# A change to a kernel

A Trainium2 kernel in raw Bass. Each change is traced through the code before it is run; then its result is given, and at the end why.

## The inputs

From the reference program:

~~~python
D_MODEL = 1024
BATCH = 1
SEQ = 1024
DEPTH = 2
GRID_W = 64
CTX_LEN = 256
N_HEADS = 8
N_KV_HEADS = 2
HEAD_DIM = 64
GROUP = N_HEADS // N_KV_HEADS
ATTN_W = N_HEADS * HEAD_DIM
KV_W = N_KV_HEADS * HEAD_DIM
SHORT_W = 512
SHORT_K = 3
CONF_W = 512
CONF_K = 31
N_BRANCH = 3
Q_BLOCK = 128
ROPE_THETA = 10000.0
RMS_EPS = 1e-6
LN_EPS = 1e-5
SPLIT_SIZES = (ATTN_W, KV_W, KV_W, ATTN_W,
               SHORT_W, SHORT_W, SHORT_W, SHORT_W,
               CONF_W, CONF_W, CONF_W,
               N_BRANCH * D_MODEL)
D_IN = sum(SPLIT_SIZES)
K_LO = ATTN_W
V_HI = ATTN_W + 2 * KV_W
kernel_name = "hybrid_gqa_shortconv_conformer_dit_block"
_drawn_inputs = setup_inputs
def setup_inputs(seed: int = 0) -> dict:
    key = jax.random.key(seed)
    ks = jax.random.split(key, 24)
    f32 = jnp.float32
    beta = (8.0 * DEPTH) ** -0.25
    def nrm(k, shape, scale):
        return jax.random.normal(k, shape, f32) * scale
    return {
        "x": nrm(ks[0], (BATCH, SEQ, D_MODEL), 1.0),
        "c": nrm(ks[1], (BATCH, D_MODEL), 1.0),
        "ctx": nrm(ks[2], (BATCH, CTX_LEN, D_MODEL), 1.0),
        "c_ctx": nrm(ks[3], (D_MODEL,), 1.0),
        "w_mod": nrm(ks[4], (DEPTH, D_MODEL, 3 * D_MODEL), D_MODEL ** -0.5),
        "b_mod": nrm(ks[5], (DEPTH, 3 * D_MODEL), 0.02),
        "w_in": nrm(ks[6], (DEPTH, D_MODEL, D_IN), D_MODEL ** -0.5),
        "q_gain": 1.0 + nrm(ks[7], (DEPTH, HEAD_DIM), 0.02),
        "k_gain": 1.0 + nrm(ks[8], (DEPTH, HEAD_DIM), 0.02),
        "w_proj_attn": nrm(ks[9], (DEPTH, ATTN_W, D_MODEL), beta * ATTN_W ** -0.5),
        "w_short_conv": nrm(ks[10], (DEPTH, SHORT_K, SHORT_W), SHORT_K ** -0.5),
        "w_proj_short": nrm(ks[11], (DEPTH, SHORT_W, D_MODEL), beta * SHORT_W ** -0.5),
        "w_conf_dw": nrm(ks[12], (DEPTH, CONF_K, CONF_W), CONF_K ** -0.5),
        "b_conf_dw": nrm(ks[13], (DEPTH, CONF_W), 0.02),
        "conf_ln_g": 1.0 + nrm(ks[14], (DEPTH, CONF_W), 0.02),
        "conf_ln_b": nrm(ks[15], (DEPTH, CONF_W), 0.02),
        "w_proj_conf": nrm(ks[16], (DEPTH, CONF_W, D_MODEL), beta * CONF_W ** -0.5),
        "b_proj_conf": nrm(ks[17], (DEPTH, D_MODEL), 0.02),
        "w_out": nrm(ks[18], (DEPTH, D_MODEL, D_MODEL), beta * D_MODEL ** -0.5),
        "post_ln_g": 1.0 + nrm(ks[19], (DEPTH, D_MODEL), 0.02),
        "post_ln_b": nrm(ks[20], (DEPTH, D_MODEL), 0.02),
    }
def setup_inputs(seed=0):
    import zlib
    import numpy as np
    out = dict(_drawn_inputs(seed))
    spreads = {}
    factors = {'ctx': 8.0,
     'c_ctx': 6.027,
     'b_mod': 6.147,
     'q_gain': 8.0,
     'k_gain': 8.0,
     'b_conf_dw': 8.0,
     'conf_ln_g': 58.661,
     'conf_ln_b': 53.441,
     'b_proj_conf': 35.364}
    for name, (base, spread) in spreads.items():
        noise = np.random.default_rng([zlib.crc32(name.encode()), seed]).standard_normal(out[name].shape)
        drawn = base * np.exp(spread * noise) if base else spread * noise
        out[name] = __import__('jax').numpy.asarray(drawn.astype(out[name].dtype))
    for name, factor in factors.items():
        out[name] = (out[name] * factor).astype(out[name].dtype)
    return out
~~~

## The kernel

This version passes the check below. Parts that the changes do not touch are left out, as marked.

~~~python
from contextlib import ExitStack
import numpy as np
import concourse.bass as bass
from concourse import mybir
F32 = mybir.dt.float32
F32R = mybir.dt.float32r
ACT = mybir.ActivationFunctionType
ALU = mybir.AluOpType
AX_X = mybir.AxisListType.X
P = 128
D = 1024
KD = D // P
LAT, CTX = 1024, 256
TALL = LAT + CTX
NTOK = TALL // P
DEPTH = 2
GRID_W = 64
HD = 64
# ... lines 19 to 26 left out
EW = 1296
# ... lines 28 to 57 left out
PT0 = (1024, 3072)
# ... lines 59 to 77 left out
def pieces(l, op):
    n = sum(len(op_cols(a, b)) for a in range(DEPTH) for b in range(N_OPS) if (a, b) < (l, op))
    return [(n + i, c, m) for i, (c, m) in enumerate(op_cols(l, op))]
# ... lines 81 to 101 left out
def chunks_until(n):
# ... lines 103 to 105 left out
    return chunk_base(l) + sum(g <= i - I_G for g, _, _ in gate_chunks(l))
def att_units(l):
    u = [(t, g, 0, NTOK) for t in range(LAT // P) for g in range(NKV)]
    if TL[l] > LAT:
        u += [(t, g, LAT // P, CTX // P) for t in range(LAT // P, NTOK) for g in range(NKV)]
    return u
def unit_base(l):
# ... lines 113 to 120 stand in the diff
    return (kt // 2,) if kt % 2 == 0 and kt < 8 else ()
def exps_at(nk, kt):
    if nk == 2:
        return (0, 1, 2, 3) if kt == 0 else ()
# ... lines 125 to 127 left out
def with_bank(l, un, h):
    return h | 1 if un > 0 and att_units(l)[un - 1][3] == 2 else h
def steps_of(l):
    return [(un, kt) for un, u in enumerate(att_units(l)) for kt in range(u[3])]
# ... lines 132 to 135 left out
def pt_table():
    out, n = {}, [0, 0]
    def put(key, bank):
        out[key] = (bank, n[bank])
        n[bank] += 1
    for l in range(DEPTH):
        U = att_units(l)
# ... lines 143 to 152 stand in the diff
SLICE_CTX = (12, 22)
def fill_table(l):
    points = [(("a", i), n) for i, n in enumerate((32, 32, 12, 20))] + [(("p", i), 24) for i in range(4)]
    for un, kt in steps_of(l):
        points.append(((un, kt), SLICE_LAT[l][kt] if att_units(l)[un][3] > 2 else SLICE_CTX[kt]))
    points.append((("e", 0), 24))
    cols = [m for _, _, m in gate_chunks(l) for _ in range(24)]
    out, at, used, want = {}, 0, 0, 0
# ... lines 161 to 178 left out
        self.eng, self.sem, self.n = eng, sem, 0
# ... lines 180 to 183 left out
def build(nc, hT_in, cvec, wmod, w8, w4, vecs, gains, rope, ident_in, outT):
    with ExitStack() as ctx:
        def sem(name):
            return ctx.enter_context(nc.semaphore(name))
# ... lines 188 to 192 left out
        def at(name, shape, dt, offset):
            return nc.alloc_sbuf_tensor_at(name, shape, dt, offset=offset)
# ... lines 195 to 197 left out
        rE = region(6 * EW * 4)
# ... lines 199 to 203 left out
        ACC = [at(f"ACC{l}", [P, KD, t], F32, rU) for l, t in enumerate(TL)]
        Mh = [at(f"Mh{l}", [P, KD, t], F32R, rU) for l, t in enumerate(TL)]
        YAh = [at(f"YAh{l}", [P, KW, t], F32R, rU + HALF) for l, t in enumerate(TL)]
        YAl = [at(f"YAl{l}", [P, KW, t], F32R, rU + HALF + KW * t * 4) for l, t in enumerate(TL)]
        Ml = [at(f"Ml{l}", [P, KD, t], F32R, rU + HALF) for l, t in enumerate(TL)]
# ... lines 209 to 221 left out
        qo = at("qo", [P, NTOK, W3], F32, rX)
        cosT = [at("cosT0", [P, TALL], F32, rX), at("cosT1", [P, TALL], F32, rE + 2 * EW * 4)]
        sinT = [at("sinT0", [P, TALL], F32, rX + B5), at("sinT1", [P, TALL], F32, rE + 3 * EW * 4)]
        kT = at("kT", [P, NKV, TALL], F32R, rX + 20480)
        Vt = at("Vt", [P, NTOK, NKV, P], F32R, rX + 30720)
        hc = at("hc", [P, KW, HCW], F32, rX)
        cv = at("cv", [P, KW, TALL], F32, rX + 21248)
        Z = [at("Z0", [P, KD, GRP], F32, rX), at("Z1", [P, KD, TALL - GRP], F32, rX + KD * GRP * 4)]
# ... lines 230 to 238 stand in the diff
        modrow = at("modrow", [P, 512], F32, rY + 8 * 4096)
        modrowA = at("modrowA", [P, 512], F32, rE + 3 * EW * 4)
        wraw = [at(f"wraw{i}", [P, D], F32, rW + i * 4096) for i in range(2)]
# ... lines 242 to 244 left out
        okh = [at(f"okh{i}", [P, D], F32R, o) for i, o in enumerate(keep)]
        okl = [at(f"okl{i}", [P, D], F32R, o + 4096) for i, o in enumerate(keep)]
# ... lines 247 to 260 left out
        ident = small("ident", [P, P])
# ... lines 262 to 276 left out
        PS = ctx.enter_context(nc.psum_tensor("PS", [P, 4096], F32))
# ... lines 278 to 281 left out
        def tbank(f, n):
            return PS[:, TB[f % 2]:TB[f % 2] + n]
        def slot(par, T):
            return PS[:, SLOT[par]:SLOT[par] + T]
# ... lines 286 to 296 left out
        wsplit = [sem(f"w_split{i}") for i in range(2)]
# ... lines 298 to 322 left out
        s_rstd = sem("rstd")
        s_kd = sem("k_roped")
        s_vhi = sem("v_hi")
# ... lines 326 to 332 stand in the diff
        s_s = sem("scores")
        s_nm = sem("neg_max")
        s_exp = sem("exp_done")
# ... lines 336 to 375 left out
        def _(sp):
            def load(n):
# ... lines 378 to 381 left out
                elif i < 0:
# ... lines 383 to 385 left out
                if n >= 2:
                    sp.wait_ge(wsplit[n % 2], n // 2 * 2)
                sp.dma_start(wraw[n % 2][:, :w], src).then_inc(wland[n % 2], 16)
            sp.dma_start(craw[:], cvec).then_inc(s_c, 16)
            sp.dma_start(ident[:], ident_in).then_inc(s_c, 16)
# ... lines 391 to 400 left out
            for l in range(DEPTH):
# ... lines 402 to 448 left out
                for q in range(N_G):
# ... lines 450 to 453 left out
                    elif q > 1:
# ... lines 455 to 463 left out
                for g in range(2):
                    c0, w = group(l, g)
                    for j in range(KD):
# ... lines 467 to 470 left out
                        elif g == 0:
                            sp.wait_ge(s_gp, N_G * (l + 1) - 1 + j)
                        sp.dma_start(e[2 + j % 2][:, c0:c0 + w], src[j][:, c0:c0 + w]).then_inc(s_hin[j], 16)
                if l + 1 < DEPTH:
                    for n in range(j0 + NJ, J0[l + 1] + 2):
                        load(n)
# ... lines 477 to 483 stand in the diff
                pool.wait_ge(wland[par], nh * 16 + 16)
                if l == DEPTH - 1 and i >= I_OUT:
                    wait_job(pool, J0[l] + (I_M if i < I_OUT + 2 else I_OUT) - 1)
                elif n >= 2:
# ... lines 488 to 491 left out
                for a in range(2):
                    s = slice(a * w // 2, (a + 1) * w // 2)
                    nc.gpsimd.tensor_copy(hi[:, s], wraw[par][:, s]).then_inc(whi[par], 1)
                    pool.wait_ge(whi[par], nh * 2 + (a + 1))
                    nc.gpsimd.tensor_tensor(lo[:, s], wraw[par][:, s],
                                            hi[:, s].bitcast(F32), ALU.subtract).then_inc(wsplit[par], 1)
            def table(turn, g, dst, tab):
                pool.wait_ge(s_rope, 32 * (turn + 1))
                pool.wait_ge(s_gain, 16 * (turn + 1))
                nc.gpsimd.tensor_tensor(
                    dst[:, :TALL].rearrange("p (t c) -> p t c", c=P),
                    tab[:].rearrange("p (t c) -> p t c", c=P),
                    gain[:, g:g + 1, :].broadcast_to([P, NTOK, P]), ALU.mult).then_inc(s_tab, 1)
# ... lines 505 to 511 left out
            for l in range(DEPTH):
# ... lines 513 to 529 left out
                rms(2)
                split(j0 + 6)
                rms(3)
                rms(4)
# ... lines 534 to 566 stand in the diff
                    split(j0 + n)
                pool.wait_ge(s_yaf, KW * (l + 1))
                for c0, n, who in segs(T):
                    nc.gpsimd.memset(hc[:, :, CPAD * who + c0:CPAD * (who + 1) + c0], 0.0).then_inc(s_pad, 1)
# ... lines 571 to 584 left out
        def _(pe):
            mmul = nc.tensor.matmul
            def products(n, T, k, hi, lo, first, last, which=(0, 1, 2), c0=0, s0=0):
                at = SLOT[n % 2] + s0
                w_hi, w_lo = split_of(n)
                for a in which:
                    w, x = ((w_hi, hi), (w_lo, hi), (w_hi, lo))[a]
                    for c, m in chunks(T):
                        ins = mmul(PS[:, at + c:at + c + m], w[:, k * P:(k + 1) * P], x[:, k, c0 + c:c0 + c + m],
                                   start=(first and a == 0), stop=(last and a == 2))
                return ins
            def job(n, T, hi, lo, before_k=None, c0=0):
# ... lines 597 to 600 left out
                for k in range(K):
                    if k % (K // 2) == 0 and not is_kept(n):
                        pe.wait_ge(wsplit[par], n // 2 * 2 + k // (K // 2) + 1)
                    if before_k is not None:
                        before_k(k)
                    ins = products(n, T, k, hi, lo, k == 0, k == K - 1, c0=c0)
                ins.then_inc(mm[par], 1)
            def first_job():
                for k in range(KD + 1):
                    if k < KD:
                        if k % 4 == 0:
                            pe.wait_ge(wsplit[0], k // 4 + 1)
# ... lines 613 to 618 left out
            def job_begun(n):
                par = n % 2
                pe.wait_ge(sfree[par], jobs_of(n) - 1)
                for k in range(KD):
                    if k % 4 == 0:
                        pe.wait_ge(wsplit[par], n // 2 * 2 + k // 4 + 1)
# ... lines 625 to 640 left out
            def stat(l, op, src, which=(0, 1, 2)):
                for f, c, n in [p for i, p in enumerate(pieces(l, op)) if i in which]:
                    piece_wait(f)
                    mmul(tbank(f, n), ones[:], src[:, c:c + n], start=True, stop=True).then_inc(t_done, 1)
# ... lines 645 to 667 left out
            for l in range(DEPTH):
# ... lines 669 to 675 left out
                def to_keys(i):
                    pe.wait_ge(s_kd, l + 1)
# ... lines 678 to 705 left out
                def gate_matmul(n, x, r, c, m):
                    k, a = divmod(r, 3)
                    if r == 0:
                        pe.wait_ge(wsplit[n % 2], n // 2 * 2 + 2)
# ... lines 710 to 712 left out
                    ins = mmul(PS[:, FB[x % 2]:FB[x % 2] + m], w[n % 2][:, k * P:(k + 1) * P], u[:, k, c:c + m],
# ... lines 714 to 718 left out
                        g, c, m = gate_chunks(l)[pos // 24]
                        gate_matmul(j0 + I_G + g, xb + pos // 24, pos % 24, c, m)
                units = att_units(l)
                ub, sb = unit_base(l), step_base(l)
# ... lines 723 to 746 stand in the diff
                    bank, n = PT[l, "T", un, kt]
                    if n > 0:
                        pe.wait_ge(pt_free[bank], n)
                    for h in range(4):
                        ins = nc.tensor.transpose(PS[:, PT0[bank] + h * P:PT0[bank] + (h + 1) * P],
                                                  Pr[:, un % 2, h, kt * P:(kt + 1) * P], ident[:])
                    ins.then_inc(pt_done[bank], 1)
                def pv(step):
                    un, kt = order[step]
                    _, g, k0, nk = units[un]
                    bank, n = PT[l, "T", un, kt]
                    b = (sb + step) % 3
                    pe.wait_ge(pt_free[bank], n + 1)
                    if kt == 0 and ub + un > 0:
                        pe.wait_ge(s_o, ub + un)
                    for a, x in enumerate((PTh, PTl)):
                        ins = mmul(PS[:, O0:O0 + 512], Vt[:, k0 + kt, g, :], x[b][:],
# ... lines 764 to 772 stand in the diff
                to_tokens(O_V, 0)
                to_tokens(O_V, 1)
                q_fill(0)
# ... lines 776 to 780 left out
                for h in range(4):
                    scores(0, h)
                    if h == 3:
                        for f, _, _ in pieces(l, O_V):
                            wait_piece(pe, f)
                        q_fill(1)
                    gate_slice(("p", h))
                pe.wait_ge(s_kv, 2 * (l + 1))
                for step, (un, kt) in enumerate(order):
                    nk = units[un][3]
                    if kt == 0:
# ... lines 792 to 798 stand in the diff
                    if step >= 2:
# ... lines 800 to 806 stand in the diff
                gate_slice(("e", 1))
                pe.wait_ge(s_o, ub + len(units))
                pe.wait_ge(f_free, xb + len(gate_chunks(l)))
# ... lines 810 to 856 left out
                for n, ks in ((n0, range(6)), (n0 + 1, (0, 1)), (n0, (6,)), (n0 + 1, (2, 3)), (n0, (7,)),
                              (n0 + 1, range(4, KD))):
                    par = n % 2
                    for k in ks:
                        if k == 0:
                            pe.wait_ge(sfree[par], jobs_of(n) - 1)
                        if k in (0, KD // 2):
                            pe.wait_ge(wsplit[par], n // 2 * 2 + 2 * k // KD + 1)
# ... lines 865 to 898 left out
        def _(act):
            fn = nc.scalar.activation
            act.wait_ge(s_c, 48)
            act.wait_ge(s_ones, 4)
            fn(csilu[:, :, 0:2], craw[:], ACT.Silu).then_inc(s_csilu, 1)
            def u_high_float(l, j, src, dst, c0, w):
                for a, m, who in segs(TALL):
                    lo, hi = max(a, c0), min(a + m, c0 + w)
                    if lo < hi:
                        ins = fn(dst[:, lo:hi], src[:, lo - c0:hi - c0], ACT.Identity,
                                 scale=mod[:, l, KD + j, who:who + 1], bias=mod[:, l, j, who:who + 1])
                ins.then_inc(s_um[0], 1)
            act.wait_ge(s_mod, 1)
            for j in range(KD):
# ... lines 913 to 916 left out
                fn(Uh[:, j, :], hL[j][:], ACT.Copy).then_inc(s_ufp, 1)
            for l in range(DEPTH):
# ... lines 919 to 921 left out
                def evac(n):
# ... lines 923 to 926 left out
                    fn(fc[n % 2][:, :Tn], slot(n % 2, Tn), ACT.Copy).then_inc(sfree[n % 2], 1)
                    wait_slot(act, j0 + n)
                    act.sem_inc(s_fc, 1)
                def copy_pieces(op, dst, scale=1.0):
                    for f, c, n in pieces(l, op):
                        act.wait_ge(t_done, f + 1)
                        fn(dst[:, c:c + n], tbank(f, n), ACT.Copy, scale=scale).then_inc(t_free[f % 2], 1)
                    wait_piece(act, f)
                def square(op):
# ... lines 936 to 941 left out
                    fn(sq[:, :Tn], raw[i % 2][:, :Tn], ACT.Square).then_inc(s_sq, 1)
                def k_hi():
                    for f, c, n in pieces(l, O_KT):
                        act.wait_ge(t_done, f + 1)
                        for g in range(NKV):
                            fn(kT[0:HD, g, c:c + n], tbank(f, n)[g * HD:(g + 1) * HD], ACT.Copy).then_inc(s_khi, 1)
                def v_hi(which):
                    for f, c, n in [pieces(l, O_V)[i] for i in which]:
                        act.wait_ge(t_done, f + 1)
                        fn(Vt[:, c // P:(c + n) // P, :, 0:HD],
                           tbank(f, n).rearrange("p (t g d) -> p t g d", g=NKV, d=HD), ACT.Copy).then_inc(s_vhi, 1)
                def gate_out(key):
                    for chunk in done_chunks(l, key):
# ... lines 955 to 960 left out
                        fn(stg[x % 2][:, :m], PS[:, FB[x % 2]:FB[x % 2] + m], ACT.Copy).then_inc(f_free, 1)
# ... lines 962 to 979 left out
                v_hi((0, 1))
                units = att_units(l)
                ub, sb = unit_base(l), step_base(l)
# ... lines 983 to 990 stand in the diff
                    m = 4 * g + h
                    act.wait_ge(s_nm, 4 * (ub + un) + with_bank(l, un, h) + 1)
                    fn(Pr[:, g, h, :nk * P], PS[:, s0:s0 + nk * P], ACT.Exp, bias=nm[:, m:m + 1],
                       accum_out=rs[:, g, h:h + 1]).then_inc(s_exp, 1)
                def o_copy(un):
                    act.wait_ge(s_pv, ub + un + 1)
                    fn(ob[HD:P], PS[HD:P, O0:O0 + 512], ACT.Copy).then_inc(s_oc, 1)
                q_hi(0)
# ... lines 999 to 1001 left out
                act.wait_ge(s_q, 4 * (l + 1))
                act.wait_ge(s_kv, 2 * (l + 1))
                for h in range(4):
                    exps(0, h)
                    if h == 3:
                        q_hi(1)
                    gate_out(("p", h))
                before = None
                for step, (un, kt) in enumerate(steps_of(l)):
                    nk = units[un][3]
# ... lines 1012 to 1019 stand in the diff
                    if un > 0 and kt == 1:
                        o_copy(un - 1)
                    if before is not None:
                        gate_out(before)
                    before = (un, kt)
# ... lines 1025 to 1032 stand in the diff
                gate_out(("e", 0))
                gate_out(("e", 1))
                for i in range(KW):
                    wait_job(act, j0 + I_ZA + i)
                    if i >= 2:
                        act.wait_ge(s_yaf, KW * l + i - 1)
                    fn(e[4 + i % 2][:, :T], slot(i % 2, T), ACT.Silu).then_inc(sfree[i % 2], 1)
# ... lines 1040 to 1044 left out
                for i in range(KW):
# ... lines 1046 to 1048 left out
                    fn(e[0][:, :T], slot(0, T), ACT.Sigmoid).then_inc(sfree[0], 1)
# ... lines 1050 to 1055 left out
                for i in range(KW):
# ... lines 1057 to 1059 left out
                    fn(e[0][:, :T], slot(0, T), ACT.Copy).then_inc(sfree[0], 1)
# ... lines 1061 to 1063 left out
                    fn(e[4][:, :T], slot(0, T), ACT.Silu).then_inc(sfree[0], 1)
                    act.wait_ge(s_ybf, KW * l + i + 1)
                    fn(Yh[:, i, :T], e[3][:, :T], ACT.Copy).then_inc(s_ybh, 1)
                def silu_z(i):
# ... lines 1068 to 1070 left out
                    fn(hc[:, i, :T], slot(i % 2, T), ACT.Silu).then_inc(sfree[i % 2], 1)
                def squares(first, srcs):
                    for n, s in enumerate(srcs):
# ... lines 1074 to 1076 left out
                        fn(e[n % 2][:, :T], s, ACT.Square).then_inc(s_lsq, 1)
# ... lines 1078 to 1093 left out
                def attn_hi(i):
                    act.wait_ge(s_yal[i % 2], 16 * (2 * l + i // 2 + 1))
                    fn(YAh[l][:, i, :T], e[i % 2][:, :T], ACT.Copy).then_inc(s_yah, 1)
# ... lines 1097 to 1100 left out
                def conf_hi(i):
                    wait_job(act, j0 + I_M + 7)
                    act.wait_ge(s_ycf, KW * l + i + 1)
                    fn(Yh[:, i, :T], cv[:, i, :T], ACT.Copy).then_inc(s_ych, 1)
                def merged_hi(j):
                    act.wait_ge(s_mgf, KD * l + j + 1)
                    fn(Mh[l][:, j, :T], e[4 + j % 2][:, :T], ACT.Copy).then_inc(s_mgh, 1)
                wait_job(act, j0 + I_ZC + 3)
                for q in range(N_G):
                    act.wait_ge(s_gl[q % 2], 16 * (N_G // 2 * l + q // 2 + 1))
                    fn(e[2 + q % 2][:, :T], e[2 + q % 2][:, :T], ACT.Sigmoid).then_inc(s_sg, 1)
# ... lines 1112 to 1128 left out
                def scaled(g, j):
# ... lines 1130 to 1134 left out
                    for a, m, who in segs(T):
                        lo, hi = max(a, c0), min(a + m, c0 + w)
                        if lo < hi:
                            ins = fn(e[j % 2][:, lo:hi], PS[:, SLOT[n % 2] + lo - c0:SLOT[n % 2] + hi - c0], ACT.Copy,
                                     scale=mod[:, l, 2 * KD + j, who:who + 1])
                    ins.then_inc(sfree[n % 2], 1)
                def group_squares(g, js):
                    c0, w = group(l, g)
                    first = 20 * l + KW + KD * g
                    for j in js:
# ... lines 1145 to 1147 left out
                        fn(e[j % 2][:, c0:c0 + w], Z[g][:, j, :w], ACT.Square).then_inc(s_lsq, 1)
# ... lines 1149 to 1161 left out
                def next_u(g, p):
# ... lines 1163 to 1167 left out
                    for j in (2 * p, 2 * p + 1):
                        act.wait_ge(s_um[j % 2], KD // 2 * (1 + g) + p + 1)
                        fn(Uh[:, j, c0:c0 + w], e[2 + j % 2][:, c0:c0 + w], ACT.Copy).then_inc(s_ufp, 1)
                def early_gate(i):
                    x = chunk_base(l + 1) - N_PRE + i
                    act.wait_ge(f_done, x + 1)
                    fn(stgP[i][:], PS[:, FB[x % 2]:FB[x % 2] + GRP], ACT.Copy).then_inc(f_free, 1)
# ... lines 1175 to 1211 left out
                else:
# ... lines 1213 to 1224 left out
                    for j in range(KD):
# ... lines 1226 to 1228 left out
                        fn(e[j % 4][:, c0:c0 + w], Z[1][:, j, :w], ACT.Square).then_inc(s_lsq, 1)
# ... lines 1230 to 1233 left out
        def _(dve):
            st = Steps(dve, c_dve)
            tt, stt, ts = nc.vector.tensor_tensor, nc.vector.scalar_tensor_tensor, nc.vector.tensor_scalar
            def mod_row(row, bank, turn):
                dve.wait_ge(s_wmu, KD * turn)
                nc.vector.tensor_copy(row[:], PS[:, bank:bank + 512]).then_inc(s_modrow, 1)
# ... lines 1240 to 1260 left out
            def u_low_float(l, j, src, dst, c0, w):
                for a, m, who in segs(TALL):
                    lo, hi = max(a, c0), min(a + m, c0 + w)
# ... lines 1264 to 1268 left out
            for j in range(KD):
# ... lines 1270 to 1273 left out
                tt(Ul[:, j, :], hL[j][:], Uh[:, j, :].bitcast(F32), ALU.subtract).then_inc(s_u, 1)
            for l in range(DEPTH):
                j0 = J0[l]
                T = TL[l]
                def mean_square(n, Tn):
# ... lines 1279 to 1281 left out
                    ts(ms[:, n % 2, :H2], ss[:, :H2], 1.0 / HD, RMS_EPS, ALU.mult, ALU.add).then_inc(s_ms, 1)
                def normed(n, Tn, A, B, dst):
                    H2 = 2 * Tn // P
                    dve.wait_ge(s_rstd, 5 * l + n + 1)
                    tt(qn[:, :Tn].rearrange("p (h d) -> p h d", d=HD),
                       raw[n % 2][:, :Tn].rearrange("p (h d) -> p h d", d=HD),
                       rstd[:, n % 2, :H2].rearrange("p (h o) -> p h o", o=1).broadcast_to([P, H2, HD]),
                       ALU.mult).then_inc(s_rawfree, 1)
# ... lines 1290 to 1294 left out
                    tt(qa[:, :Tn], qn[:, :Tn], A[:, :Tn], ALU.mult)
                    def pair(x, a):
                        return x[:, :Tn].rearrange("p (b a c) -> p b a c", a=2, c=HD // 4)[:, :, a, :]
                    tt(pair(qb, 0), pair(qn, 1), pair(B, 0), ALU.mult)
                    st.done(tt(pair(qb, 1), pair(qn, 0), pair(B, 1), ALU.mult))
                    return dst(Tn)
                def k_out(Tn):
                    tt(kd[:], qa[:], qb[:], ALU.add).then_inc(s_kd, 1)
                def q_out(i):
                    def f(Tn):
                        tt(qo[:, :Tn // P, i * P:(i + 1) * P], qa[:, :Tn].rearrange("p (t c) -> p t c", c=P),
                           qb[:, :Tn].rearrange("p (t c) -> p t c", c=P), ALU.add).then_inc(s_q, 1)
                    return f
                def k_lo():
                    for i, (f, c, n) in enumerate(pieces(l, O_KT)):
                        for g in range(NKV):
                            dve.wait_ge(s_khi, 6 * l + 2 * i + g + 1)
                            ins = tt(kT[HD:P, g, c:c + n], tbank(f, n)[g * HD:(g + 1) * HD],
                                     kT[0:HD, g, c:c + n].bitcast(F32), ALU.subtract)
# ... lines 1314 to 1316 left out
                def v_lo(which):
                    for i in which:
                        f, c, n = pieces(l, O_V)[i]
                        dve.wait_ge(s_vhi, 3 * l + i + 1)
                        tt(Vt[:, c // P:(c + n) // P, :, HD:P].rearrange("p t g d -> p (t g) d"),
                           tbank(f, n).rearrange("p (h d) -> p h d", d=HD),
                           Vt[:, c // P:(c + n) // P, :, 0:HD].rearrange("p t g d -> p (t g) d").bitcast(F32),
                           ALU.subtract).then_inc(t_free[f % 2], 1)
# ... lines 1325 to 1338 left out
                v_lo((0, 1))
                units = att_units(l)
                ub, sb = unit_base(l), step_base(l)
# ... lines 1342 to 1349 stand in the diff
                    m = 4 * g + h
                    dve.wait_ge(s_s, 4 * (ub + un) + with_bank(l, un, h) + 1)
                    nc.vector.reduce_max(nm[:, m:m + 1], PS[:, s0:s0 + nk * P], AX_X, negate=True).then_inc(s_nm, 1)
                def norm(un, h):
                    x, nk = 4 * (ub + un) + h, units[un][3]
# ... lines 1355 to 1359 left out
                    ts(p, p, r, None, ALU.mult).then_inc(s_pn, 1)
                def o_out(un):
                    t, g, _, _ = units[un]
                    dve.wait_ge(s_oc, ub + un + 1)
                    dst = qo[:, t, g * 4 * HD:(g + 1) * 4 * HD].rearrange("p (a q) -> p a q", q=P)
                    hi, lo = (x.rearrange("p (a b q) -> p a b q", a=2, b=2)
                              for x in (PS[0:HD, O0:O0 + 512], ob[HD:P]))
                    for b in range(2):
                        ins = tt(dst[b * HD:(b + 1) * HD], hi[:, :, b], lo[:, :, b], ALU.add)
                    ins.then_inc(s_o, 1)
                q_lo(0)
# ... lines 1371 to 1376 left out
                q_lo(1)
                norm(0, 3)
                for step, (un, kt) in enumerate(steps_of(l)):
                    nk = units[un][3]
                    b = (sb + step) % 3
                    bank, n = PT[l, "T", un, kt]
                    dve.wait_ge(pt_hi[bank], n + 1)
                    tt(PTl[b][:], PS[:, PT0[bank]:PT0[bank] + 512], PTh[b][:].bitcast(F32),
                       ALU.subtract).then_inc(pt_free[bank], 1)
                    if un > 0 and kt == 1:
                        o_out(un - 1)
# ... lines 1388 to 1400 stand in the diff
                    if i >= 2:
                        dve.wait_ge(s_yast[i % 2], 16 * (2 * l + 1))
                    wait_slot(dve, j0 + I_ZA + i)
                    tt(e[2 + i % 2][:, :T].rearrange("p (t c) -> p t c", c=P), qo[:, :T // P, i * P:(i + 1) * P],
                       e[4 + i % 2][:, :T].rearrange("p (t c) -> p t c", c=P), ALU.mult).then_inc(s_yaf, 1)
                tap_at = [0]
                def conv_taps(count):
                    for s in range(tap_at[0], tap_at[0] + count):
                        i, tap = s // len(TAPS), TAPS[s % len(TAPS)]
                        wt = V_WC + i * CONF_K + tap
                        for c0, n, who in segs(T):
                            ins = stt(cv[:, i, c0:c0 + n], hc[:, i, CPAD * who + c0 + tap:CPAD * who + c0 + tap + n],
                                      vec[:, l, wt:wt + 1], cv[:, i, c0:c0 + n], ALU.mult, ALU.add)
# ... lines 1414 to 1420 left out
                for i in range(KW):
# ... lines 1422 to 1424 left out
                    for c0, m, who in segs(T):
                        ins = tt(hc[:, i, CPAD * (1 + who) + c0:CPAD * (1 + who) + c0 + m],
                                 PS[:, SLOT[1] + c0:SLOT[1] + c0 + m], e[0][:, c0:c0 + m], ALU.mult)
# ... lines 1428 to 1430 left out
                    for c0, m, who in segs(T):
                        ins = ts(cv[:, i, c0:c0 + m], hc[:, i, CPAD * (1 + who) + c0:CPAD * (1 + who) + c0 + m],
                                 vec[:, l, wt:wt + 1], vec[:, l, V_BDW + i:V_BDW + i + 1], ALU.mult, ALU.add)
# ... lines 1434 to 1443 left out
                for i in range(KW):
# ... lines 1445 to 1447 left out
                    for c0, m, who in segs(T):
                        ins = tt(e[1][:, SPAD * (1 + who) + c0:SPAD * (1 + who) + c0 + m],
                                 PS[:, SLOT[1] + c0:SLOT[1] + c0 + m], e[0][:, c0:c0 + m], ALU.mult)
# ... lines 1451 to 1466 left out
                    tt(e[3][:, :T], e[2][:, :T], e[4][:, :T], ALU.mult).then_inc(s_ybf, 1)
                    conv_taps(TAPS_SB)
                    dve.wait_ge(s_ybh, KW * l + i + 1)
                    tt(Yl[:, i, :T], e[3][:, :T], Yh[:, i, :T].bitcast(F32), ALU.subtract).then_inc(s_yb, 1)
# ... lines 1471 to 1486 left out
                for i in range(KW):
                    tt(cv[:, i, :T], cv[:, i, :T], e[4][:, :T], ALU.subtract).then_inc(s_dev, 1)
# ... lines 1489 to 1493 left out
                def conf_norm(i):
                    tt(cv[:, i, :T], cv[:, i, :T], e[4][:, :T], ALU.mult).then_inc(s_norm, 1)
                def conf_out(i):
                    dve.wait_ge(s_hact, KW * l + i + 1)
                    wait_slot(dve, j0 + I_ZC + i)
                    tt(cv[:, i, :T], cv[:, i, :T], hc[:, i, :T], ALU.mult).then_inc(s_ycf, 1)
                def attn_lo(i):
                    dve.wait_ge(s_yah, KW * l + i + 1)
                    tt(YAl[l][:, i, :T], e[i % 2][:, :T], YAh[l][:, i, :T].bitcast(F32), ALU.subtract).then_inc(s_ya, 1)
                def conf_lo(i):
                    dve.wait_ge(s_ych, KW * l + i + 1)
                    tt(Yl[:, i, :T], cv[:, i, :T], Yh[:, i, :T].bitcast(F32), ALU.subtract).then_inc(s_yc, 1)
                def merged_lo(j):
                    dve.wait_ge(s_mgh, KD * l + j + 1)
                    tt(Ml[l][:, j, :T], e[4 + j % 2][:, :T], Mh[l][:, j, :T].bitcast(F32), ALU.subtract).then_inc(s_mg, 1)
                for q in range(N_G):
# ... lines 1510 to 1516 left out
                    if branch == 0:
                        tt(ACC[l][:, j, :T], y, gate, ALU.mult).then_inc(sfree[n % 2], 1)
                    elif branch == 1:
                        tt(tmp, y, gate, ALU.mult).then_inc(sfree[n % 2], 1)
                    else:
                        if j >= 2:
                            dve.wait_ge(s_mg, KD * l + j - 1)
                        stt(tmp, y, vec[:, l, V_BPC + j:V_BPC + j + 1], gate, ALU.add, ALU.mult).then_inc(sfree[n % 2], 1)
# ... lines 1525 to 1562 left out
                def deviations(g, js):
                    c0, w = group(l, g)
                    first = 20 * l + KW + KD * g
                    for j in js:
                        tt(Z[g][:, j, :w], Z[g][:, j, :w], e[4][:, c0:c0 + w], ALU.subtract).then_inc(s_dev, 1)
# ... lines 1568 to 1573 left out
                def normalised(g, js):
                    c0, w = group(l, g)
                    for j in js:
                        tt(Z[g][:, j, :w], Z[g][:, j, :w], e[4][:, c0:c0 + w], ALU.mult).then_inc(s_norm, 1)
                def next_u(g, p):
# ... lines 1579 to 1583 left out
                    for j in (2 * p, 2 * p + 1):
                        dve.wait_ge(s_ufp, KD * (1 + g) + j + 1)
                        tt(Ul[:, j, c0:c0 + w], e[2 + j % 2][:, c0:c0 + w], Uh[:, j, c0:c0 + w].bitcast(F32),
                           ALU.subtract).then_inc(s_u, 1)
# ... lines 1588 to 1618 left out
                else:
                    c0, w = group(l, 1)
                    for j in range(KD):
                        tt(Z[1][:, j, :w], Z[1][:, j, :w], e[4][:, c0:c0 + w], ALU.subtract).then_inc(s_dev, 1)
# ... lines 1623 to 1647 left out
    both = np.stack([np.concatenate([x, x], 1) for x in (c, s)]).astype(np.float32)
# ... lines 1649 to 1688 left out
~~~

## The check

Each version is built for the chip and then run in the instruction-level simulator with its race detector on. The run must end, and the outputs must be finite and agree with the reference within bounds. A version can fail by a data race, a semaphore race, a deadlock, NaN or inf, wrong values, a read of memory that it has not written, or a refusal by the build. The simulator fills memory that was never written with NaN and refuses most reads of bytes that still belong to an earlier tile. The race detector takes semaphore waits and drains, with what follows from them, as order. Queue order serves between TensorE's matmuls and transposes, except in the row-tile case below; on another engine it does not order a compute instruction's write after an earlier compute instruction's read, whatever the distance. It also counts as data races, when nothing orders them, two engines on one PSUM bank and 32-partition quadrant, reads included; two matmuls from different row tiles of one tiling mode into one bank and quadrant; and two Pool instructions in which different Q7 cores both read or both write the same 16 partitions, the cores being counted from each operand's start partition. A wait on an engine's compute instruction covers its earlier compute instructions. Most reads of SBUF or PSUM bytes last written under another tensor's name are refused, padding included.

## Change 1, to the kernel above

~~~diff
--- before.py
+++ after.py
@@ -113,8 +113,16 @@
     return sum(len(att_units(a)) for a in range(l))
 def step_base(l):
     return sum(u[3] for a in range(l) for u in att_units(a))
-def q_at(nk):
-    return 5 if nk > 2 else 1
+def q_next(l, un, kt):
+    U = att_units(l)
+    long, to_short = U[un][3] > 2, un + 1 < len(U) and U[un + 1][3] == 2
+    if long and kt == 5:
+        v = un + 2
+    elif kt == (8 if long else 1) and to_short:
+        v = un + 3
+    else:
+        return None
+    return v if v < len(U) else None
 def heads_at(nk, kt):
     if nk == 2:
         return (0, 1, 2, 3) if kt == 0 else ()
@@ -143,10 +151,10 @@
         put((l, "q", 0, 0), 0)
         put((l, "q", 1, 0), 1)
         for un, kt in steps_of(l):
-            nk = U[un][3]
             put((l, "T", un, kt), kt % 2)
-            if un + 2 < len(U) and kt == q_at(nk):
-                put((l, "q", un + 2, 0), 0 if nk > 2 else 1)
+            v = q_next(l, un, kt)
+            if v is not None:
+                put((l, "q", v, 0), (kt + 1) % 2 if U[un][3] > 2 else 1)
     return out
 PT = pt_table()
 SLICE_LAT = {0: (4, 9, 4, 7, 4, 7, 4, 9, 9, 9), 1: (2, 7, 2, 6, 2, 5, 2, 6, 6, 6)}
@@ -230,9 +238,7 @@
         e = [at(f"e{i}", [P, EW], F32, rE + i * EW * 4) for i in range(6)]
         kd = at("kd", [P, TALL], F32, rE + 2 * EW * 4)
         stg = [at(f"stg{i}", [P, 512], F32, rE + i * 2048) for i in range(2)]
-        qd = [at(f"qd{i}", [P, 4, 2, HD], F32, rE + 4096 + i * 2048) for i in range(2)]
-        qTh = [at(f"qTh{i}", [P, 512], F32R, rE + 8192 + i * 2048) for i in range(2)]
-        qTl = [at(f"qTl{i}", [P, 512], F32R, rE + 12288 + i * 2048) for i in range(2)]
+        qT = [at(f"qT{i}", [P, 2, 512], F32R, rE + 8192 + i * 4096) for i in range(2)]
         ob = at("ob", [P, 512], F32, rE + 16384)
         PTh = [at(f"PTh{i}", [P, 512], F32R, rE + 18432 + i * 2048) for i in range(3)]
         PTl = [at(f"PTl{i}", [P, 512], F32R, rE + 24576 + i * 2048) for i in range(3)]
@@ -326,7 +332,7 @@
         s_khi = sem("k_hi")
         s_kv = sem("kv_ready")
         s_q = sem("q_ready")
-        s_qd = sem("q_duplicated")
+        s_qd = sem("q_doubled")
         pt_done = [sem(f"pt_done{i}") for i in range(2)]
         pt_hi = [sem(f"pt_hi{i}") for i in range(2)]
         pt_free = [sem(f"pt_free{i}") for i in range(2)]
@@ -477,7 +483,9 @@
             sp.wait_ge(s_outst, 16 * 2 * KD)
         @block.gpsimd
         def _(pool):
+            latest = [0]
             def split(n):
+                latest[0] = n
                 l, i = tile_of(n)
                 w, par, nh = wide(i), n % 2, n // 2
                 hi, lo = split_of(n)
@@ -534,33 +542,31 @@
                 split(j0 + 7)
                 units = att_units(l)
                 ub = unit_base(l)
-                def dup(un):
-                    t, g, _, _ = units[un]
-                    if un >= 2:
-                        bank, n = PT[l, "q", un - 2, 0]
-                        pool.wait_ge(pt_done[bank], n + 1)
-                    else:
-                        pool.wait_ge(s_q, 4 * l + 2 * un + 2)
-                        pool.wait_ge(s_kd, l + 1)
-                    nc.gpsimd.tensor_copy(
-                        qd[un % 2][:],
-                        qo[:, t, g * 4 * HD:(g + 1) * 4 * HD].rearrange("p (h u d) -> p h u d", h=4, u=1)
-                        .broadcast_to([P, 4, 2, HD])).then_inc(s_qd, 1)
+                def double(un):
+                    bank, n = PT[l, "q", un, 0]
+                    pool.wait_ge(wsplit[latest[0] % 2], latest[0] // 2 * 2 + 2)
+                    pool.wait_ge(pt_free[bank], n + 1)
+                    nc.gpsimd.tensor_copy(qT[un % 2][HD:P], qT[un % 2][0:HD].bitcast(F32)).then_inc(s_qd, 1)
+                    pool.wait_ge(s_qd, ub + un + 1)
                 def refill(key):
                     for g in done_tiles(l, key):
                         split(j0 + I_G + g + 2)
-                dup(0)
-                for i in range(4):
-                    refill(("a", i))
-                dup(1)
-                dup(2)
-                for i in range(4):
+                refill(("a", 0))
+                refill(("a", 1))
+                double(0)
+                refill(("a", 2))
+                refill(("a", 3))
+                for i in range(3):
                     refill(("p", i))
-                dup(3)
+                double(1)
+                refill(("p", 3))
                 for un, kt in steps_of(l):
-                    if kt == q_at(units[un][3]) and un + 4 < len(units):
-                        dup(un + 4)
+                    v, short = q_next(l, un, kt), units[un][3] == 2
+                    if v is not None and not short:
+                        double(v)
                     refill((un, kt))
+                    if v is not None and short:
+                        double(v)
                 refill(("e", 0))
                 refill(("e", 1))
                 for n in range(I_ZA + 2, I_CONF + 2):
@@ -723,24 +729,25 @@
                 order = steps_of(l)
                 def q_fill(un):
                     bank, n = PT[l, "q", un, 0]
-                    pe.wait_ge(s_qd, ub + un + 1)
+                    t, g, _, _ = units[un]
+                    if un < 2:
+                        pe.wait_ge(s_q, 4 * l + 2 * un + 2)
                     if n > 0:
                         pe.wait_ge(pt_free[bank], n)
-                    for h in range(4):
-                        ins = nc.tensor.transpose(PS[:, PT0[bank] + h * P:PT0[bank] + (h + 1) * P],
-                                                  qd[un % 2][:, h].rearrange("p a d -> p (a d)"), ident[:])
+                    for a in range(2):
+                        ins = nc.tensor.transpose(PS[:, PT0[bank] + a * P:PT0[bank] + (a + 1) * P],
+                                                  qo[:, t, (2 * g + a) * P:(2 * g + a + 1) * P], ident[:])
                     ins.then_inc(pt_done[bank], 1)
                 def scores(un, h):
                     _, g, k0, nk = units[un]
-                    bank, n = PT[l, "q", un, 0]
-                    pe.wait_ge(pt_free[bank], n + 1)
+                    pe.wait_ge(s_qd, ub + un + 1)
                     s0 = score_at(h, nk)
                     before = 4 * (ub + un) + (0 if with_bank(l, un, 0) else h)
                     if before > 0:
                         pe.wait_ge(s_exp, before)
                     for c, m in chunks(nk * P):
-                        for a, x in enumerate((qTh, qTl)):
-                            ins = mmul(PS[:, s0 + c:s0 + c + m], x[un % 2][:, h * P:(h + 1) * P],
+                        for a in range(2):
+                            ins = mmul(PS[:, s0 + c:s0 + c + m], qT[un % 2][:, a, h * P:(h + 1) * P],
                                        kT[:, g, k0 * P + c:k0 * P + c + m], start=(a == 0), stop=(a == 1))
                     ins.then_inc(s_s, 1)
                 def turn_probs(un, kt):
@@ -764,9 +771,10 @@
                                    start=(kt == 0 and a == 0), stop=(kt == nk - 1 and a == 1))
                     if kt == nk - 1:
                         ins.then_inc(s_pv, 1)
-                def next_q(un, kt, nk):
-                    if un + 2 < len(units) and kt == q_at(nk):
-                        q_fill(un + 2)
+                def next_q(un, kt):
+                    v = q_next(l, un, kt)
+                    if v is not None:
+                        q_fill(v)
                 wait_slot(pe, j0 + 4)
                 gate_slice(("a", 0))
                 gate_slice(("a", 1))
@@ -792,7 +800,7 @@
                         pe.wait_ge(s_pn, 4 * (ub + un + 1))
                     turn_probs(un, kt)
                     if nk > 2:
-                        next_q(un, kt, nk)
+                        next_q(un, kt)
                     if un + 1 < len(units):
                         for h in heads_at(nk, kt):
                             scores(un + 1, h)
@@ -800,7 +808,7 @@
                         pv(step - 2)
                     gate_slice((un, kt))
                     if nk == 2:
-                        next_q(un, kt, nk)
+                        next_q(un, kt)
                 pv(len(order) - 2)
                 pv(len(order) - 1)
                 gate_slice(("e", 0))
@@ -983,8 +991,11 @@
                 def q_hi(un):
                     bank, n = PT[l, "q", un, 0]
                     act.wait_ge(pt_done[bank], n + 1)
-                    fn(qTh[un % 2][:], PS[:, PT0[bank]:PT0[bank] + 512], ACT.Copy,
-                       scale=HD ** -0.5).then_inc(pt_hi[bank], 1)
+                    for b in range(2):
+                        ins = fn(qT[un % 2][0:HD, 0].rearrange("p (a b q) -> p a b q", a=2, b=2)[:, :, b],
+                                 PS[b * HD:(b + 1) * HD, PT0[bank]:PT0[bank] + 256].rearrange("p (a q) -> p a q", a=2),
+                                 ACT.Copy, scale=HD ** -0.5)
+                    ins.then_inc(pt_hi[bank], 1)
                 def exps(un, h):
                     g, nk = un % 2, units[un][3]
                     s0 = score_at(h, nk)
@@ -1012,8 +1023,9 @@
                     bank, n = PT[l, "T", un, kt]
                     act.wait_ge(pt_done[bank], n + 1)
                     fn(PTh[(sb + step) % 3][:], PS[:, PT0[bank]:PT0[bank] + 512], ACT.Copy).then_inc(pt_hi[bank], 1)
-                    if nk > 2 and un + 2 < len(units) and kt == q_at(nk):
-                        q_hi(un + 2)
+                    v = q_next(l, un, kt)
+                    if nk > 2 and v is not None:
+                        q_hi(v)
                     if un + 1 < len(units):
                         for h in exps_at(nk, kt):
                             exps(un + 1, h)
@@ -1025,8 +1037,8 @@
                     if nk == 2 and kt == 1:
                         gate_out(before)
                         before = None
-                        if un + 2 < len(units):
-                            q_hi(un + 2)
+                        if v is not None:
+                            q_hi(v)
                 o_copy(len(units) - 1)
                 if before is not None:
                     gate_out(before)
@@ -1342,8 +1354,11 @@
                 def q_lo(un):
                     bank, n = PT[l, "q", un, 0]
                     dve.wait_ge(pt_hi[bank], n + 1)
-                    stt(qTl[un % 2][:], PS[:, PT0[bank]:PT0[bank] + 512], HD ** -0.5, qTh[un % 2][:].bitcast(F32),
-                        ALU.mult, ALU.subtract).then_inc(pt_free[bank], 1)
+                    hi, lo = (qT[un % 2][0:HD, a].rearrange("p (a b q) -> p a b q", a=2, b=2) for a in range(2))
+                    for b in range(2):
+                        ins = stt(lo[:, :, b], PS[b * HD:(b + 1) * HD, PT0[bank]:PT0[bank] + 256].rearrange(
+                            "p (a q) -> p a q", a=2), HD ** -0.5, hi[:, :, b].bitcast(F32), ALU.mult, ALU.subtract)
+                    ins.then_inc(pt_free[bank], 1)
                 def maxes(un, h):
                     g, nk = un % 2, units[un][3]
                     s0 = score_at(h, nk)
@@ -1388,13 +1403,14 @@
                     if un + 1 < len(units):
                         for h in heads_at(nk, kt):
                             maxes(un + 1, h)
-                    if nk > 2 and un + 2 < len(units) and kt == q_at(nk):
-                        q_lo(un + 2)
+                    v = q_next(l, un, kt)
+                    if nk > 2 and v is not None:
+                        q_lo(v)
                     if un + 1 < len(units):
                         for h in norms_at(nk, kt):
                             norm(un + 1, h)
-                    if nk == 2 and un + 2 < len(units) and kt == q_at(nk):
-                        q_lo(un + 2)
+                    if nk == 2 and v is not None:
+                        q_lo(v)
                 o_out(len(units) - 1)
                 dve.wait_ge(s_o, ub + len(units))
                 for i in range(KW):
~~~

### Trace

1. Hunks in order.
- `q_next` replaces `q_at`: it picks the unit v whose queries are prepared at a step.
- `pt_table`: q entries go to bank `(kt + 1) % 2` in long units, bank 1 in short ones.
- Buffers: `qd`, `qTh`, `qTl` go. `qT[i]` [P, 2, 512] F32R sits at rE+8192 and rE+12288.
- `s_qd` is renamed only.
- Pool: `latest`, and `double` for `dup`, at new places among the refills.
- PE: `q_fill` transposes `qo` directly (two 128-column transposes). `scores` waits `s_qd`.
- ACT `q_hi` and DVE `q_lo`: two half-partition instructions each into `qT[0:HD]`.
- Loop calls use `q_next`.

2. Schedule of v. Layer 0 has units 0..15 with nk=10 and 16..19 with nk=2. Long un at kt=5 gives un+2: (0,5)→2, (7,5)→9, (14,5)→16, (15,5)→17. (15,8) gives 18, since U[16] is short. (16,1) gives 19. (17,1) gives 20, out of range, so None. (18,1) gives None too, and unit 19 has no short successor. Layer 1, from the `TL` test, would hold only long units: (15,5)→17 is None and kt=8 never fires. If it held short ones it would follow layer 0. Each unit is produced once, in ascending order, so `s_qd >= ub + un + 1` means exactly this unit.

3. Do the bank sequences agree on all engines? At (0,5): T5 bank 1, q2 bank 0, T6 bank 0. At (15,8): T7 bank 1, T8 bank 0, q18 bank 1, T9 bank 1. At (16,1): T bank 1, q19 bank 1, next T of unit 17 bank 0. PE calls `turn_probs` then `q_fill`, ACT issues `PTh` then `q_hi`, DVE `PTl` then `q_lo`, all within the same step. The index n therefore matches `pt_done`, `pt_hi` and `pt_free` alike. `q_fill` waits `pt_free[bank] >= n`, so the previous occupant has been read.

4. Does preparing 18 at (15,8) overwrite queries still wanted? It goes to qT[0], used by unit 16. `heads_at` issues scores(16,0..3) at kt 0, 2, 4, 6 of unit 15. The transposes at kt=8 follow on PE, and ACT waits their `pt_done`, which covers the earlier matmuls. 19 goes to qT[1]; scores(17) are all issued at (16,0) and the fill is at (16,1). For un+2 at kt=5, scores(un) belong to the preceding unit. The old Pool and DVE reads are behind the `s_qd` that those scores awaited. All three writers are ordered.

5. Layout. A `qo` block of 128 columns holds two heads. Transposed, partition = b*64+d and column = a*128+q. For b=0 the destination view picks columns 0..127 and 256..383 (heads 0 and 2); for b=1 it picks heads 1 and 3 from PSUM partitions 64..127. So h=2a+b, the order in which `scores` slices `h * P` and the order implied by the old `(h u d)` view. Columns (2g+a)*P reach at most 384+128=512. Hi in index 0 and lo in index 1, doubled to 64..127, meet kT's hi and lo halves: (qhi+qlo)(khi+klo), as before.

6. Are the operands legal? ACT reads PSUM from partition 0 or 64 and writes SBUF partition 0. The DVE `stt` has one PSUM input and one SBUF input, so neither the two-PSUM-input warning nor the different-quadrant hang of the Trainium skill's VectorE page applies. Pool copies SBUF 0..63 to 64..127, with no PSUM operand. Its output is F32R from an F32 bitcast, the form `split` also uses. The source shape [64,2,512] equals the destination's, and every byte was written under the name `qT` by ACT (index 0) and DVE (index 1).

7. Pool cores. Counted from the start partition, core 0 writes 64..79 in `double`, while full-height splits use core 4 there. Question: is something unordered on either side? Before it stands the wait on `wsplit[latest[0] % 2]` at `latest[0] // 2 * 2 + 2`. For n=7 that is 8: four tiles of parity 1, two increments each, so it is the last half of that split. No Pool instruction follows the latest split except an earlier `double`, which ends with its own `s_qd` wait. The same wait separates later splits. The read side, partitions 0..63, uses the same cores as a full-height read. The wait pairs around `double` close this, including the GPSIMD warning that consecutive Pool instructions are no barrier.

8. Startup data. `q_fill(0)` waits `s_q >= 4l+2`, covering q_out 0 and 1, which hold columns 0..255 for g=0. Unit 1 waits 4l+4 for columns 256..511. Each q_out writes all tokens, so units from 2 on need nothing more. The removed `s_kd` wait protected nothing PE lacks: `to_keys` already waits it. `o_out(un)` overwrites only unit un's block, after `s_oc`, hence after PV and after that unit's transpose.

9. Memory reuse at q_lo(0). DVE now writes rE+10240..12288 early; formerly that was qTh[1]. kd spans 10368..15488, which the former qTl[0] at 12288 already overlapped at this same point, so its PE readers had to be finished. The sliver 10240..10368 adjoins e[1], whose lower bytes at 8192 ACT wrote at q_hi(0) before and still does. DVE's write follows that `pt_hi`. The placement of qn, qa, qb and the table destinations is left out; no printed line puts another live tensor there. After attention, e[1..3] are reused behind `s_o`, which follows the last scores and so the last `double`.

10. Deadlock at startup. Pool runs refill a0, a1, then `double(0)`, which needs PE `q_fill(0)`, ACT `q_hi(0)`, DVE `q_lo(0)`. PE's printed order has slices a0 and a1, then the V transposes and `q_fill(0)`; lines 776 to 780 are left out but come later. The tiles for a0 and a1 have been split. `double(1)` follows refill p2, and PE reaches `q_fill(1)` after slices p0..p2 and before p3. Neither needs refill p3.

11. Deadlock in the loop. At kt=5 Pool waits for `q_lo(v)` before refill((un,5)). PE fills v before its own gate slice at that step. DVE's `maxes` at kt=5 is empty, since heads fall on even kt, and at 8 there is none. ACT runs `q_hi` before exps. So nothing upstream wants that refill. At (16,1) `double(19)` stands after the refill, matching PE's gate slice then `q_fill`. ACT's `o_copy(15)` needs pv(15,9), issued at that step before the slice, and its `gate_out` needs slices already issued. DVE's norms for 17 rest on scores(17) from (16,0). scores(19) come at (18,0). No cycle appears.

12. Added pairs of instructions. Each pair increments on its second member, and a wait on it covers the first. PSUM readers ACT then DVE are separated by `pt_hi`; PE's rewrite waits `pt_free`. PE reads 128 partitions of `qT` only after `s_qd`, which follows both lower-half writers.

13. Weighing. No fault is found in counts, banks, layout or order. The riskiest access is the Pool cross-half copy. It is closed by `pool.wait_ge(wsplit[...])` and `pool.wait_ge(pt_free[bank], n + 1)` before it, and `pool.wait_ge(s_qd, ub + un + 1)` after. What remains open is memory placement and startup lines not printed. The forecast is a pass.

Verdict before the run: it passes the check (chance of passing: 79 in 100).

### Result

The version passed the check. It also gave the right result on a Trainium2 chip.

## Why change 1 passed

A near version failed with a data race:

~~~text
RaceCondition: Serialization hazard (Pool instruction with Q7 core 4 writing SBUF partitions 64-79 then Pool instruction with Q7 core 0 writing SBUF partitions 64-79): the earlier instruction is Pool instruction #54 and engine Pool is only synchronized with Pool instructions through #53 when the current instruction issues; two Q7 cores both reading, or both writing, the same 16 SBUF partitions at the same time can corrupt data and hang the Pool engine (seen on trn2 hardware). Make the Pool engine wait for the earlier instruction's completion before it issues the current one.
Earlier instruction:
[cut]
~~~

From that version to this one:

~~~diff
--- before.py
+++ after.py
@@ -484,5 +484,7 @@
         @block.gpsimd
         def _(pool):
+            latest = [0]
             def split(n):
+                latest[0] = n
                 l, i = tile_of(n)
                 w, par, nh = wide(i), n % 2, n // 2
@@ -543,6 +545,8 @@
                 def double(un):
                     bank, n = PT[l, "q", un, 0]
+                    pool.wait_ge(wsplit[latest[0] % 2], latest[0] // 2 * 2 + 2)
                     pool.wait_ge(pt_free[bank], n + 1)
                     nc.gpsimd.tensor_copy(qT[un % 2][HD:P], qT[un % 2][0:HD].bitcast(F32)).then_inc(s_qd, 1)
+                    pool.wait_ge(s_qd, ub + un + 1)
                 def refill(key):
                     for g in done_tiles(l, key):
~~~

The fragile spot is the Pool copy in `double`, `tensor_copy(qT[un % 2][HD:P], ...)`. Its output starts at partition 64, so Q7 core 0 writes partitions 64-79. A full-height `split` writes them with core 4. The near version lacks both added waits, and its message names this order: instruction #54, core 4 writing, then core 0 writing, with Pool synchronized only through #53.

The pair is likely the last `ALU.subtract` of the latest split followed by the copy. #53 would be its hi copy, already awaited through `whi[par]`. `pt_free[bank]` is incremented by DVE; for the reported pair it can cover through PE only splits whose tiles PE has already waited for, so there it does not order the last subtract of the latest split.

`pool.wait_ge(wsplit[latest[0] % 2], latest[0] // 2 * 2 + 2)` waits for that second subtract, since each split increments its semaphore twice. `pool.wait_ge(s_qd, ub + un + 1)` covers the reverse order, copy then next split. Removing only that second wait is not run.

The deciding rule comes from the message and the check: two cores must not both write the same 16 partitions unordered. The Trainium skill's GPSIMD page adds that consecutive Pool instructions are no barrier between cores.

The trace in hindsight. The forecast was right, and step 7 decided it: it found core 0 against core 4 on 64..79 and closed both orders with the waits. Its value for n=7 recounts to 7 // 2 * 2 + 2 = 8.

Step 9 has one false phrase, "The sliver 10240..10368 adjoins e[1]". `e[1]` spans 5184 to 10368 from rE, so the sliver lies inside it. The conclusion does not change.

Step 9 also left the placement of `qn`, `qa`, `qb` and the table destinations open, and step 10 rested partly on left-out startup lines. The pass settles both for the check: no race or stale read, no deadlock. The correct chip result is a separate observation of this version.

To carry over. When a Pool copy whose output starts at partition 64 is placed among full-height Pool instructions, recount the Q7 cores from each operand's start. Then look for a completion wait on the Pool instruction before the copy and one on the copy before the next.
